# A change to a kernel

A Trainium2 kernel in raw Bass. Each change is traced through the code before it is run; then its result is given, and at the end why.

## The inputs

From the reference program:

~~~python
D_MODEL = 2048
BATCH = 1
SEQ = 256
DEPTH = 1
N_MIXERS = 3
PLE_DIM = 256
NORM_EPS = 1e-6
NEG_INF = -1e30
TINY = 1e-30
Q_BLOCK = 128
N_BUCKETS = 32
BUCKET_MAX_DIST = 2048
N_BIAS_HEADS = 16
LRU_WIDTH = D_MODEL
LRU_BLOCKS = 8
LRU_BLOCK_W = LRU_WIDTH // LRU_BLOCKS
CONV_W = 4
LRU_C = 8.0
DIL_PATTERNS = ((128, 1), (512, 4), (2048, 16))
N_DIL = len(DIL_PATTERNS)
DIL_HEADS = 16
DIL_HEAD_DIM = 64
DIL_WIDTH = DIL_HEADS * DIL_HEAD_DIM
DIL_IN_COLS = N_DIL * 3 * DIL_WIDTH + DIL_WIDTH
NSA_HEADS = 16
NSA_KV_GROUPS = 4
NSA_REP = NSA_HEADS // NSA_KV_GROUPS
NSA_HEAD_DIM = 128
NSA_WIDTH = NSA_HEADS * NSA_HEAD_DIM
NSA_KV_WIDTH = NSA_KV_GROUPS * NSA_HEAD_DIM
CMP_BLOCK = 32
CMP_STRIDE = 16
CMP_HIDDEN = 512
SEL_BLOCK = 64
SEL_TOPK = 16
WIN = 512
SEL_QCHUNK = 16
FORCE_BONUS = 1e4
NSA_SPLITS = (NSA_WIDTH,) + (NSA_KV_WIDTH,) * 6 + (3 * NSA_HEADS, NSA_WIDTH)
NSA_IN_COLS = sum(NSA_SPLITS)
CTX_LEN = 256
GRID_W = 64
D_CONV = D_MODEL // 2
CONV_WIDTH = 31
def setup_inputs(seed=0):
    out = dict(first_inputs(seed))
    for name, value in second_inputs(seed + 1).items():
        if name != "x":
            out[name + "_2"] = value
    return out
def setup_inputs(seed=0):
    import zlib
    import numpy as np
    out = dict(_drawn_inputs(seed))
    spreads = {}
    factors = {'a_b_r': 23.717,
     'a_b_i': 8.0,
     'ctx_2': 8.0,
     'c_ctx_2': 8.0,
     'b_mod_2': 2.765,
     'norm_pre_mix_2': 4.624,
     'norm_post_mix_2': 6.061,
     'norm_pre_mlp_2': 5.13,
     'norm_post_mlp_2': 6.042,
     'conv_dw_b_2': 42.97,
     'conv_ln_g_2': 52.377,
     'conv_ln_b_2': 200.0,
     'hgrn_lb_logits_2': 8.0,
     'hgrn_norm_g_2': 7.763}
    for name, (base, spread) in spreads.items():
        noise = np.random.default_rng([zlib.crc32(name.encode()), seed]).standard_normal(out[name].shape)
        drawn = base * np.exp(spread * noise) if base else spread * noise
        out[name] = jnp.asarray(drawn.astype(out[name].dtype))
    for name, factor in factors.items():
        out[name] = (out[name] * factor).astype(out[name].dtype)
    return out
~~~

## The kernel

This version passes the check below. Parts that the changes do not touch are left out, as marked.

~~~python
from contextlib import ExitStack
import numpy as np
import concourse.bass as bass
from concourse import mybir
F32 = mybir.dt.float32
FR = mybir.dt.float32r
U8 = mybir.dt.uint8
ALU = mybir.AluOpType
ACT = mybir.ActivationFunctionType
AX_X = mybir.AxisListType.X
P = 128
T = 256
D = 2048
# ... lines 14 to 23 stand in the diff
KB = 256
PARAMS = [
    ("norm_pre", 16), ("norm_post", 16), ("conv_w", 64), ("conv_b", 16), ("b_r", 16), ("b_i", 16),
# ... lines 27 to 29 left out
PCOL = {}
_at = 0
for _n, _w in PARAMS:
    PCOL[_n] = _at
# ... lines 34 to 36 left out
class Line:
# ... lines 38 to 46 left out
    def op(self, fn, *waits, inc=True):
        self.queue.append((self.needs(waits), fn, self.sem if inc else None, 1))
        if inc:
            self.n += 1
        return (self.sem, self.n)
    def dma(self, fn, sem, count, *waits):
        self.queue.append((self.needs(waits), fn, sem, 16))
        return (sem, 16 * count)
    def last(self):
        return (self.sem, self.n)
# ... lines 57 to 59 left out
def build(nc, ctx, ins, out):
    def sb(name, shape, dt):
        return ctx.enter_context(nc.sbuf_tensor(name, shape, dt))
# ... lines 63 to 66 left out
    WF = sb("WF", [P, NF, BLK], F32)
    WH = sb("WH", [P, NB, BLK], FR)
    WL = sb("WL", [P, NB, BLK], FR)
    SR = sb("SR", [P, 64 * KB], FR)
# ... lines 71 to 81 stand in the diff
    ring = [sem(f"s_w{i}") for i in range(NF)]
    s_par, s_mk, s_c, s_p, s_keep, s_back, s_out = (
        sem(n) for n in ("s_par", "s_mk", "s_c", "s_p", "s_keep", "s_back", "s_out"))
    s_x = [sem(f"s_x{q}") for q in range(4)]
    def area(at, tiles, t=T):
        a = AR[:, int(at * KB):int(at * KB) + tiles * t]
        return a.rearrange("p (k t) -> p k t", t=t)
# ... lines 89 to 91 left out
    def raw(ap):
        return ap.bitcast(F32)
    def par(name, i=0, n=1):
        return PR[:, PCOL[name] + i:PCOL[name] + i + n]
# ... lines 96 to 100 left out
    RW = AR[0:2, 80 * KB:82 * KB]
    ident = CN[:, 0:128]
    eps = CN[:, 128:129]
    zero_c = CN[:, 129:130]
    bank_free = [[] for _ in range(8)]
# ... lines 106 to 112 stand in the diff
    def issue(i):
        b = blocks[i]
        src = ins[b["name"]][b["index"]][:, b["lo"]:b["lo"] + BLK]
        b["landed"] = sp.dma(lambda e, i=i, src=src: e.dma_start(WF[:, i % NF, :], src),
                             ring[i % NF], i // NF + 1, blocks[i - NF]["freed"] if i >= NF else None)
    def split(i):
# ... lines 119 to 121 left out
        used = taken[k - NB] if k >= NB else None
        hi = act.op(lambda e: e.activation(WH[:, k % NB, :], WF[:, i % NF, :], ACT.Copy), b["landed"], used)
        b["split"] = b["freed"] = dve.op(lambda e: e.tensor_tensor(
            WL[:, k % NB, :], WF[:, i % NF, :], raw(WH[:, k % NB, :]), ALU.subtract), hi, used)
    def mod_close():
        cg = mod_state["open"]
        mod_state["open"] = None
        for v in range(2 if cg < 8 else 1):
# ... lines 130 to 134 left out
            dst = (MOD if v == 0 else MODC)[:, 4 * cg:4 * cg + 4]
# ... lines 136 to 141 left out
    def mod_product(i):
        b = blocks[i]
        cg, kp = divmod(b["index"], 8)
# ... lines 145 to 151 left out
        if kp == 7:
# ... lines 153 to 160 left out
            for v in range(2 if cg < 8 else 1):
                dst = (MOD if v == 0 else MODC)[:, 4 * cg:4 * cg + 4]
# ... lines 163 to 169 left out
    def mod_sum(i):
        b = blocks[i]
        cg, kp = divmod(b["index"], 8)
        if kp == 0 and mod_state["open"] is not None:
            mod_close()
        for x in range(2):
            kt = 2 * kp + x
            w = WF[:, i % NF, 512 * x:512 * x + 512]
            for v in range(2 if cg < 8 else 1):
                c = cf[:, 16 * v + kt:16 * v + kt + 1]
                m = MA[v]
                if kt == 0:
                    d = dve.op(lambda e, w=w, c=c, m=m: e.tensor_scalar(m, w, c, None, ALU.mult), b["landed"], cf_ok,
                               mod_state["free"], mod_state["acc"])
                else:
                    d = dve.op(lambda e, w=w, c=c, m=m: e.scalar_tensor_tensor(m, w, c, m, ALU.mult, ALU.add),
                               b["landed"], (dve.sem, dve.n - (1 if cg < 8 else 0)))
# ... lines 187 to 198 stand in the diff
                    break
                fill -= 1
# ... lines 201 to 207 stand in the diff
            stream["issued"] += 1
    background = []
    def step(n=1):
        for _ in range(n):
            while background:
# ... lines 213 to 248 left out
    def product(g, tiles, moving, ready, first=True, last=True, both=False):
# ... lines 250 to 266 left out
    def linear_pair(S, ready, evacs, between=None, produce=None):
        gs = [next_bank(), next_bank()]
        made = 0
        for h in range(2):
# ... lines 271 to 282 left out
            for k in range(8):
# ... lines 284 to 286 left out
                for n, (b, slot) in enumerate(two):
                    w = [b["split"], ready[8 * h + k], *(bank_free[gs[n]] if h == 0 and k == 0 else ())]
                    wh, wl = WH[:, slot, k * P:k * P + P], WL[:, slot, k * P:k * P + P]
                    hi, lo = S[:, 8 * h + k, 0, :], S[:, 8 * h + k, 1, :]
# ... lines 291 to 305 left out
    def project(j, S, ready, make, between=None, produce=None):
        if isinstance(j, tuple):
            linear_pair(S, ready, [make(x) for x in j], between, produce)
        else:
            linear(S, ready, make(j))
    def linear(S, ready, evac, halves=2):
# ... lines 312 to 318 left out
        bank_free[g] = evac(bank[g][:, 0:T], tok)
    def linear_both(evac):
# ... lines 321 to 324 left out
        for h in range(2):
            begin()
            tok = product(g, [(k * P, 8 * h + k) for k in range(8)], moving,
                          lambda kt: [um_ready[kt], uc_ready[kt]], first=h == 0, last=h == 1, both=True)
            end(tok)
# ... lines 330 to 336 stand in the diff
        for lo in los:
            blocks.append({"name": name, "index": index, "lo": lo})
    def add_pair(kind, name, one, two, fill=()):
        order.append((kind, (one, two)))
# ... lines 341 to 369 stand in the diff
    for j in range(4):
        add("plep", "ple_p", j, (0,))
# ... lines 372 to 380 stand in the diff
    for t in range(24):
        add("i" if t < 8 else "ff" if t < 16 else "fb", "w_in", t)
        add_mod(0 if t < 8 else 3, 160)
    for t in range(24, 32):
        add("q", "w_in", t)
# ... lines 386 to 410 left out
    par_in = None
    sp.dma(lambda e: e.dma_start(PR[:, :], ins["params"]), s_par, 1)
    par_in = sp.dma(lambda e: e.dma_start(CN[:, :], ins["consts"]), s_par, 2)
    XT = area(0, 16)
    xv = ins["xT"].rearrange("p (k t) -> p k t", t=T)
    x_in = [sp.dma(lambda e, q=q: e.dma_start(XT[:, 4 * q:4 * q + 4, :], xv[:, 4 * q:4 * q + 4, :]), s_x[q], 1)
            for q in range(4)]
# ... lines 418 to 468 stand in the diff
        return dve.op(fn, dve.last(), *w)
    chain(lambda e: e.tensor_scalar(nl, lam, -1.0, None, ALU.mult), par_in)
    t = chain(lambda e: e.tensor_tensor(al, nl, lam, ALU.max))
    t = act.op(lambda e: e.activation(el, al, ACT.Exp, scale=-1.0), t)
# ... lines 473 to 496 left out
    lb_tok = chain(lambda e: e.tensor_scalar(oml, lb, -1.0, 1.0, ALU.mult, ALU.add))
    XCf = area(32, 8)
# ... lines 499 to 524 stand in the diff
            yield
# ... lines 526 to 554 stand in the diff
            begin()
            f0 = 4 * g + 2 * b
            for ri in range(2):
                for n in range(2):
# ... lines 559 to 563 left out
                    dst = (RR if ri == 0 else II)[:, ft % 4, :]
                    bias = par("b_r" if ri == 0 else "b_i", ft)
                    a = act.op(lambda e, dst=dst, gk=gk, bias=bias: e.activation(
                        dst, bank[gk][:, 0:T], ACT.Sigmoid, bias=bias), tok, rec_done.get(g - 1))
                    bank_free[gk] = [a]
            end(tok)
        gates_done[g] = tok
        background.append(recurrence(g))
    ys_ready = {}
# ... lines 573 to 584 stand in the diff
                                  h)
        chains.append(rest())
        return [d]
    sq_tok = {}
    def square_in(ft, src, tok):
# ... lines 590 to 601 left out
    def scaled_out(YO, scale, scale_tok, fresh):
        def evac(ft, ps, tok):
            y = YO[:, ft, :]
            act.op(lambda e: e.activation(y, ps, ACT.Copy, scale=scale(ft)), tok, scale_tok(ft), *fresh)
# ... lines 606 to 614 stand in the diff
        return inv_rms(7, T, dst, m, [dve.last()])
    def add_normed(X, YO, rs, rs_tok, k, w=1, *waits):
        d = dve.op(lambda e: e.tensor_tensor(YO[:, k:k + w, :], YO[:, k:k + w, :], rs_b(rs, w), ALU.mult),
                   rs_tok, act.last(), *waits)
# ... lines 619 to 641 stand in the diff
    ds_ready = {}
    x2_tok = {}
    uc_ready, um_ready = [], []
    gsc, gscc, gga, gsf, ggf = (small(16) for _ in range(5))
# ... lines 646 to 656 stand in the diff
    XT2 = area(32, 16)
    UM = split_area(0, 16)
    MID = split_area(32, 16)
    YO2 = area(48, 16)
    MT = area(64, 4)
    SQB = area(72, 8)
# ... lines 663 to 684 stand in the diff
    def totals(Tt):
        return Tt.rearrange("p (n two) -> p n two", two=2)
    def spread(Tt, which, m):
        v = totals(Tt)[:, :, which]
        return bass.AP(tensor=v.tensor, offset=v.offset, ap=[v.ap[0], v.ap[1], [0, m]])
# ... lines 690 to 702 stand in the diff
            k0 = blocks_of(KF, m)[:, :, 0, :]
            k1 = blocks_of(KBk, m)[:, :, 1, :]
# ... lines 705 to 713 left out
                tf, tb = nf, nb
                yield
# ... lines 716 to 722 stand in the diff
                c = slice(h * T + st * P, h * T + st * P + P)
                for x, (src, bk) in enumerate(((flat(Vc), 4), (KF, 4), (KBk, 5))):
                    o = bank[bk][:, (x % 2) * 256 + st * P:(x % 2) * 256 + st * P + P]
                    tt = pe.op(lambda e, o=o, s=src[:, c]: e.transpose(o, s, ident), kdone, par_in,
                               *bank_free[4], *bank_free[5])
# ... lines 728 to 745 left out
    def alternating(X, quad0, m, head):
# ... lines 747 to 750 left out
        return bass.AP(tensor=X.tensor, offset=start, ap=[X.ap[0]] + ap)
    def hgrn_pair(pr):
        h0 = 2 * pr
        KK = AR[:, 40 * KB:44 * KB]
        QQ = AR[:, 44 * KB:48 * KB]
# ... lines 756 to 769 stand in the diff
        dq = dve.op(lambda e: e.tensor_tensor(qb, q, b, ALU.mult))
        d = dve.op(lambda e: e.tensor_tensor(KD, kf, kb, ALU.add), d)
        for h in range(2):
            for st in range(2):
                o = bank[6][:, (2 * h + st) * P:(2 * h + st + 1) * P]
# ... lines 775 to 777 left out
        bank_free[6] = [vt]
# ... lines 779 to 781 left out
        for qd in range(2):
            for h in range(2):
                o = bank[4][:, (2 * qd + h) * P:(2 * qd + h + 1) * P]
                c = slice(h * T + qd * P, h * T + qd * P + P)
                t = pe.op(lambda e, o=o, l=KD[:, c], r=q[:, c]: e.matmul(o, l, r, start=True, stop=True,
                                                                         skip_group_check=True),
# ... lines 788 to 790 left out
        bank_free[4] = [sdiag]
# ... lines 792 to 799 left out
        while m < P:
# ... lines 801 to 806 left out
            for qd in range(2):
                for h in range(2):
# ... lines 809 to 811 left out
                    t = pe.op(lambda e, o=o, l=l, r=r: e.matmul(o, l, r, start=True, stop=True,
                                                                skip_group_check=True),
# ... lines 814 to 839 left out
        for h in range(2):
            lo, hi = slice(h * T, h * T + P), slice(h * T + P, h * T + T)
            o = bank[4][:, h * P:h * P + P]
            pe.op(lambda e, o=o, l=kf[:, lo], r=qf[:, hi]: e.matmul(o, l, r, start=True, stop=True,
                                                                    skip_group_check=True), d, *bank_free[4])
            o = bank[4][:, 256 + h * P:256 + h * P + P]
            t = pe.op(lambda e, o=o, l=kb[:, hi], r=qb[:, lo]: e.matmul(o, l, r, start=True, stop=True,
                                                                        skip_group_check=True))
        so = act.op(lambda e: e.activation(S4[:, 1:3, :], bank[4][:, :].rearrange("p (a x) -> p a x", a=2),
                                           ACT.Copy), t)
        bank_free[4] = [so]
# ... lines 851 to 867 left out
        a2 = act.op(lambda e: e.activation(q, bank[6][:, :], ACT.Copy), t, d)
        bank_free[6] = [a2]
        fwd["o", pr] = a2
        yield
    def readout(pr, ready):
# ... lines 873 to 882 stand in the diff
            d = dve.op(lambda e, h=h, oh=oh: e.scalar_tensor_tensor(
                oh, oh, par("hng", h0 + h), KD[:, h * T:h * T + T], ALU.mult, ALU.mult), rt)
# ... lines 885 to 892 stand in the diff
        d = last
        wcol = lambda j, t: par("dw_w", j * 8 + t)
        for t in range(8):
            u, o = CV[:, t, :], CO[:, t, :]
            d = dve.op(lambda e, t=t, u=u, o=o: e.tensor_scalar(o, u, wcol(15, t), par("dw_b", t), ALU.mult, ALU.add),
                       last)
            offs = [x for x in range(-15, 16) if x] if t < 4 else [x for x in range(-3, 4) if x]
            for n, x in enumerate(offs):
                if t < 4:
                    u3, o3 = (z.rearrange("p (r w) -> p r w", w=64) for z in (u, o))
                    src = u3[:, :, max(x, 0):64 + min(x, 0)]
                    dst = o3[:, :, max(-x, 0):64 + min(-x, 0)]
                else:
                    src = u[:, 64 * max(x, 0):T + 64 * min(x, 0)]
                    dst = o[:, 64 * max(-x, 0):T + 64 * min(-x, 0)]
# ... lines 908 to 912 left out
        ACC2, MU = SQ[0], SQ[1]
        r = dve.op(lambda e: e.tensor_reduce(ACC2, CO.rearrange("p k t -> p t k"), AX_X, ALU.add), d, act.last(),
                   pool.last())
# ... lines 916 to 923 stand in the diff
        a = act.op(lambda e: e.activation(CV, CO, ACT.Square), d)
        r = dve.op(lambda e: e.tensor_reduce(ACC2, CV.rearrange("p k t -> p t k"), AX_X, ALU.add), a)
# ... lines 926 to 933 stand in the diff
            d = dve.op(lambda e, t=t: e.tensor_scalar(CO[:, t, :], CO[:, t, :], par("ln_g", t), par("ln_b", t),
                                                      ALU.mult, ALU.add), d)
        a = act.op(lambda e: e.activation(CV, CO, ACT.Sigmoid), d)
        yield
        fwd["co"] = dve.op(lambda e: e.tensor_tensor(CO, CO, CV, ALU.mult), a)
# ... lines 939 to 950 stand in the diff
            toks["vc"][t] = act.op(lambda e: e.activation(Vc[:, t, :], pc, ACT.Copy), tok, *phase)
            return [toks["vc"][t]]
        return evac
    def evac_f(t, X, C, kx, kc, dcol):
# ... lines 955 to 977 left out
    def times_sigmoid(dst, key, t, before):
        def evac(ps, tok):
# ... lines 980 to 987 left out
            chains.append(rest())
            return [a]
        return evac
    phase = []
# ... lines 992 to 1004 stand in the diff
            gates(j)
        elif kind == "gate":
            if j - 16 not in h_tok:
# ... lines 1008 to 1035 left out
        elif kind == "pleg":
            def make_ds(k):
                if k % 2:
                    return
                d = add_normed(XT, YO, RSTD[0], r1, k, 2)
                a = act.op(lambda e: e.activation(DS[:, k:k + 2, 0, :], XT[:, k:k + 2, :], ACT.Copy), d,
                           *after_c, *(after_p if k == 14 else ()))
                ds_ready[k] = ds_ready[k + 1] = dve.op(lambda e: e.tensor_tensor(
# ... lines 1044 to 1050 stand in the diff
                        d = dve.op(lambda e: e.tensor_tensor(s, s, PP[:, j, :], ALU.mult), a, pp_tok[j])
                        x2_tok[j] = dve.op(lambda e: e.tensor_tensor(XT[:, j, :], XT[:, j, :], s, ALU.add), d)
                        square_in(j, XT[:, j, :], x2_tok[j])
# ... lines 1054 to 1059 left out
            project(j, DS, ds_ready, pleg_evac, produce=make_ds)
            if first:
                after_n = [dve.last(), act.last(), *after_c]
            if j == 5:
# ... lines 1064 to 1070 stand in the diff
                x3_done = [dve.last(), act.last()]
                phase = [pe.last(), dve.last(), act.last(), pool.last()]
            def cv_evac(j):
                def evac(ps, tok):
                    t = j - 40
# ... lines 1076 to 1089 stand in the diff
        elif kind == "i":
            if first:
                finish()
                background.append(conv_branch())
# ... lines 1094 to 1164 left out
        elif kind == "mlp1":
            if first:
# ... lines 1167 to 1169 left out
                d0 = dve.op(lambda e: e.scalar_tensor_tensor(gsf, MOD[:, 64:80], 1.0, par("npl", 0, 16), ALU.add,
                                                             ALU.mult), *mods_done(12, 20))
                dead = [pe.last(), dve.last()]
                for k in range(0, KT, 4):
                    d = add_normed(XT2, YO1, RSTD[0], r4, k, 4, back)
                    q = SQB[:, k % 8:k % 8 + 4, :]
                    a = act.op(lambda e, k=k, q=q: e.activation(q, XT2[:, k:k + 4, :], ACT.Square), d, *dead,
                               sq_tok.get(("b", k - 8)))
                    if k == 12:
# ... lines 1179 to 1185 stand in the diff
                fresh = [pe.last(), dve.last()]
            q = (j[0] if isinstance(j, tuple) else j) // 16
# ... lines 1188 to 1190 left out
            def mlp1_evac(j):
                def evac(ps, tok, m=j % 16, dead=dead, mid_ready=mid_ready):
                    r, r2 = MT[:, m % 2, :], MT[:, 2 + m % 2, :]
                    a0 = act.op(lambda e: e.activation(r, ps, ACT.Relu), tok, mid_ready.get(m - 2), *dead)
                    def rest():
                        yield
                        d = dve.op(lambda e: e.tensor_tensor(r2, r, r, ALU.mult), a0)
                        a = act.op(lambda e: e.activation(MID[:, m, 0, :], r2, ACT.Copy), d)
                        yield
                        mid_ready[m] = dve.op(lambda e: e.tensor_tensor(MID[:, m, 1, :], r2, raw(MID[:, m, 0, :]),
                                                                        ALU.subtract), a)
# ... lines 1202 to 1208 stand in the diff
            if first:
                y2_tok = {}
                dead = [pe.last(), dve.last()]
            def mlp2_evac(ps, tok):
# ... lines 1213 to 1221 left out
    d0 = dve.op(lambda e: e.tensor_tensor(ggf, MOD[:, 80:96], par("nql", 0, 16), ALU.mult), *mods_done(20, 24))
    r6 = stat(RSTD[0])
    ov = out.rearrange("p (k t) -> p k t", t=T)
# ... lines 1225 to 1292 left out
        "w_in": tiles(a["w_in_2"][0], P),
# ... lines 1294 to 1309 left out
~~~

## The check

Each version is built for the chip and then run in the instruction-level simulator with its race detector on. The run must end, and the outputs must be finite and agree with the reference within bounds. A version can fail by a data race, a semaphore race, a deadlock, NaN or inf, wrong values, a read of memory that it has not written, or a refusal by the build. The simulator fills memory that was never written with NaN and refuses most reads of bytes that still belong to an earlier tile. The race detector takes semaphore waits and drains, with what follows from them, as order. Queue order serves between TensorE's matmuls and transposes, except in the row-tile case below; on another engine it does not order a compute instruction's write after an earlier compute instruction's read, whatever the distance. It also counts as data races, when nothing orders them, two engines on one PSUM bank and 32-partition quadrant, reads included; two matmuls from different row tiles of one tiling mode into one bank and quadrant; and two Pool instructions in which different Q7 cores both read or both write the same 16 partitions, the cores being counted from each operand's start partition. A wait on an engine's compute instruction covers its earlier compute instructions. Most reads of SBUF or PSUM bytes last written under another tensor's name are refused, padding included.

## Change 1, to the kernel above

~~~diff
--- before.py
+++ after.py
@@ -14,10 +14,10 @@
 KT = D // P
 BLK = 1024
 NF = 4
-NB = 3
+NB = 4
 LA = 2
 GBANKS = 4
-STRIDE_A = 4
+STRIDE_A = 2
 STRIDE_X = 4
 STRIDE_Q = 3
 STRIDE_H = 4
@@ -71,11 +71,11 @@
     PR = sb("PR", [P, NPARAM], F32)
     CN = sb("CN", [P, NCONST], F32)
     MK = sb("MK", [P, 7, P], U8)
-    ONES = sb("ONES", [P, 3, P], F32)
+    ONES = sb("ONES", [P, P], F32)
     MOD = sb("MOD", [P, 96], F32)
     MODC = sb("MODC", [P, 32], F32)
     SM = sb("SM", [P, 384], F32)
-    AR = sb("AR", [P, 95 * KB], F32)
+    AR = sb("AR", [P, 89 * KB], F32)
     bank = [ctx.enter_context(nc.psum_tensor(f"bank{i}", [P, 512], F32)) for i in range(8)]
     DR = nc.dram_tensor("x_kept", (P, KT * T), F32, kind="Internal").ap()
     pe, act, dve, pool, sp = (Line(sem(n)) for n in ("s_pe", "s_act", "s_dve", "s_pool", "s_sp"))
@@ -106,7 +106,7 @@
     blocks = []
     stream = {"issued": 0, "ready": 0, "at": 0, "bank": 0, "split": 0, "used": 0}
     taken = []
-    MA = [AR[:, 93 * KB:95 * KB], AR[:, 86 * KB:88 * KB]]
+    MA = [AR[:, 87 * KB:89 * KB], AR[:, 62 * KB:64 * KB]]
     mod_state = {"acc": None, "open": None, "free": None, "row": None}
     mod_tok = {}
     rate = {"stride": STRIDE_A, "since": 0}
@@ -187,12 +187,12 @@
         mod_state["acc"] = b["freed"] = d
         if kp == 7:
             mod_state["open"], mod_state["closing"] = cg, d
-    def prepare(fill=0):
+    def prepare(fill=0, ahead=LA):
         n = len(blocks)
-        while stream["ready"] < n and (stream["split"] <= stream["used"] + LA or fill):
+        while stream["ready"] < n and (stream["split"] <= stream["used"] + ahead or fill):
             i = stream["ready"]
             b = blocks[i]
-            if b["name"] != "mod" and stream["split"] > stream["used"] + LA:
+            if b["name"] != "mod" and stream["split"] > stream["used"] + ahead:
                 break
             if b.get("fill"):
                 if not fill:
@@ -201,7 +201,7 @@
             while stream["issued"] < min(i + NF, n):
                 issue(stream["issued"])
                 stream["issued"] += 1
-            (split if b["name"] != "mod" else mod_product if b.get("fill") else mod_sum)(i)
+            (split if b["name"] != "mod" else mod_product if b.get("pe") else mod_sum)(i)
             stream["ready"] += 1
         while stream["issued"] < min(stream["ready"] + NF, n):
             issue(stream["issued"])
@@ -330,7 +330,7 @@
             tick()
         bank_free[g] = evac(bank[g][:, 0:T], bank[g][:, T:2 * T], tok)
     order = []
-    filled = (0, 1, 20, 21)
+    filled = (0, 1, 2, 3, 8, 20, 21)
     mods = [i for i in range(192) if i // 8 not in filled]
     def add(kind, name, index, los=(0, BLK), arg=None):
         order.append((kind, index if arg is None else arg))
@@ -341,29 +341,35 @@
         for lo in (0, BLK):
             for index in (one, two):
                 blocks.append({"name": name, "index": index, "lo": lo})
-            if lo == 0:
+            if lo == (0 if kind == "xb" else BLK):
                 add_fill(*fill)
     def add_mod(n, until):
         for _ in range(n):
             if mods and mods[0] < until:
                 blocks.append({"name": "mod", "index": mods.pop(0), "lo": 0})
+    spread_out = [i for i in range(192) if i // 8 in (2, 3)]
+    def add_spread():
+        if spread_out:
+            blocks.append({"name": "mod", "index": spread_out.pop(0), "lo": 0, "pe": True})
     def add_fill(*groups):
         for cg in groups:
             for kp in range(8):
-                blocks.append({"name": "mod", "index": 8 * cg + kp, "lo": 0, "fill": True})
+                blocks.append({"name": "mod", "index": 8 * cg + kp, "lo": 0, "pe": True, "fill": True})
     add_pair("xb", "a_in", 0, 1, (0,))
     for j in range(1, 8):
         for n in range(2):
             add("xb", "a_in", 2 * j + n)
-        add_mod(j % 2, 64)
+            if j > 1 or n:
+                add_spread()
         if j % 2 == 0 and j >= 2:
             add("gates", "a_gates", j // 2 - 1)
     for j in range(16):
         add("gate", "a_in", 16 + j)
         if j == 1:
             add("gates", "a_gates", 3)
-        if j % 4:
-            add_mod(1, 64)
+        add_spread()
+        add_mod(int(j % 2 or j == 14), 64)
+    assert not spread_out
     for j in range(16):
         add("aout", "a_out", j)
         add_mod(1, 64)
@@ -372,9 +378,9 @@
     add_pair("pleg", "ple_g", 0, 1, (1,))
     for j in range(2, 16):
         add("pleg", "ple_g", j)
-        add_mod(1, 64)
-    add_mod(64, 64)
-    add_pair("cv", "w_in", 40, 41)
+        add_mod(j % 2, 64)
+    assert mods[0] >= 64
+    add_pair("cv", "w_in", 40, 41, (8,))
     for t in range(42, 56):
         add("cv" if t < 48 else "cg", "w_in", t)
         add_mod(1, 160)
@@ -418,51 +424,71 @@
     while stream["issued"] < NF:
         issue(stream["issued"])
         stream["issued"] += 1
-    MF = area(80, 4).rearrange("p k t -> p (k t)")[:, 0:7 * P].rearrange("p (l t) -> p l t", t=P)
-    PT = area(84, 2)
+    MF = area(64, 4).rearrange("p k t -> p (k t)")[:, 0:7 * P].rearrange("p (l t) -> p l t", t=P)
+    PT = area(56, 2)
     late = {}
     def load_late():
-        t = sp.dma(lambda e: e.dma_start(MF, ins["masks"]), s_mk, 1)
-        late["p"] = sp.dma(lambda e: e.dma_start(PT, ins["pT"].rearrange("p (k t) -> p k t", t=T)), s_p, 1)
+        t = sp.dma(lambda e: e.dma_start(MF, ins["masks"]), s_mk, 1, rx_tok)
+        late["p"] = sp.dma(lambda e: e.dma_start(PT, ins["pT"].rearrange("p (k t) -> p k t", t=T)), s_p, 1,
+                           ux_ready[-1])
         late["mk"] = dve.op(lambda e: e.tensor_copy(MK[:, :, :], MF), t)
     CT = area(24, 16)
     c_in = []
     def load_ctx(*waits):
         c_in.append(sp.dma(lambda e: e.dma_start(CT, ins["ctxT"].rearrange("p (k t) -> p k t", t=T)), s_c, 1, *waits))
-    for i, v in enumerate((1.0 / D, 1.0 / 1024, 1.0 / 128)):
-        ones_ok = pool.op(lambda e, i=i, v=v: e.memset(ONES[:, i, :], v))
-    TMP = 88
+    ones_ok = pool.op(lambda e: e.memset(ONES[:, :], 1.0))
+    TMP = 82
     SQ = [area(TMP, 1)[:, 0, :], area(TMP + 1, 1)[:, 0, :]]
     ACC = area(TMP + 2, 1)[:, 0, :]
     RSTD = [area(TMP + 3, 1)[:, 0, :], area(TMP + 4, 1)[:, 0, :]]
-    def inv_rms(g, cols, dst, tok, free=()):
-        a = act.op(lambda e: e.activation(dst, bank[g][:, 0:cols], ACT.Sqrt, bias=eps), tok, par_in, *free)
+    def inv_rms(g, cols, dst, tok, free=(), n=D):
+        a = act.op(lambda e: e.activation(dst, bank[g][:, 0:cols], ACT.Sqrt, bias=eps, scale=1.0 / n), tok, par_in, *free)
         bank_free[g] = [a]
         return dve.op(lambda e: e.reciprocal(dst, dst), a)
-    def mean_of(g, which, src, tok, cols=T):
-        return pe.op(lambda e: e.matmul(bank[g][:, 0:cols], ONES[:, which, :], src, start=True, stop=True,
+    def sum_of(g, src, tok, cols=T):
+        return pe.op(lambda e: e.matmul(bank[g][:, 0:cols], ONES[:, :], src, start=True, stop=True,
                                         skip_group_check=True), tok, ones_ok, *bank_free[g])
+    lows = []
+    def normed(S, X, gain, sh, rs, rs_tok, m_tok, ready, fresh, k, tmp):
+        t = tmp[:, k % 3, :]
+        d = dve.op(lambda e: e.scalar_tensor_tensor(t, X[:, k, :], gain[:, k:k + 1], rs, ALU.mult, ALU.mult),
+                   rs_tok, m_tok, ready[k - 3] if k >= 3 else None, *fresh)
+        if sh is None:
+            a = act.op(lambda e: e.activation(S[:, k, 0, :], t, ACT.Copy), d, *fresh)
+        else:
+            a = act.op(lambda e: e.activation(S[:, k, 0, :], t, ACT.Identity, bias=sh(k)), d, *fresh)
+        def low():
+            if sh is None:
+                ready.append(dve.op(lambda e: e.tensor_tensor(S[:, k, 1, :], t, raw(S[:, k, 0, :]), ALU.subtract), a))
+            else:
+                ready.append(dve.op(lambda e: e.scalar_tensor_tensor(
+                    S[:, k, 1, :], t, sh(k), raw(S[:, k, 0, :]), ALU.add, ALU.subtract), a))
+        if k:
+            lows.pop()()
+        lows.append(low)
+        if k == KT - 1:
+            lows.pop()()
     UX = split_area(0, 16)
     UC = split_area(32, 16)
     BIG = area(64, 16)
-    rx = []
-    def mean_square_x():
-        a = act.op(lambda e: e.activation(BIG, XT, ACT.Square), *x_in)
-        r = dve.op(lambda e: e.tensor_reduce(ACC, BIG.rearrange("p k t -> p t k"), AX_X, ALU.add), a)
-        m = mean_of(7, 0, ACC, r)
-        rx.append(inv_rms(7, T, RX, m))
     cs = small(32)
     cf = small(32)
     a = act.op(lambda e: e.activation(cs, PR[:, PCOL["c"]:PCOL["c"] + 32], ACT.Sigmoid), par_in)
     cf_ok = dve.op(lambda e: e.tensor_tensor(cf, cs, PR[:, PCOL["c"]:PCOL["c"] + 32], ALU.mult), a)
     ux_ready = []
-    for k in range(KT):
-        a = act.op(lambda e, k=k: e.activation(UX[:, k, 0, :], XT[:, k, :], ACT.Copy, scale=par("norm_pre", k)),
-                   x_in[k // 4], par_in)
-        ux_ready.append(dve.op(lambda e, k=k: e.scalar_tensor_tensor(
-            UX[:, k, 1, :], XT[:, k, :], par("norm_pre", k), raw(UX[:, k, 0, :]), ALU.mult, ALU.subtract),
-            a, par_in))
-    RX = RSTD[0]
+    RX = RSTD[1]
+    PARTS = area(TMP, 4)
+    for q in range(4):
+        a = act.op(lambda e, q=q: e.activation(BIG[:, 4 * q:4 * q + 4, :], XT[:, 4 * q:4 * q + 4, :], ACT.Square),
+                   x_in[q])
+        r = dve.op(lambda e, q=q: e.tensor_reduce(
+            PARTS[:, q, :], BIG[:, 4 * q:4 * q + 4, :].rearrange("p k t -> p t k"), AX_X, ALU.add), a)
+        m = pe.op(lambda e, q=q: e.matmul(bank[7][:, 0:T], ONES[:, :], PARTS[:, q, :], start=q == 0, stop=q == 3,
+                                          skip_group_check=True), r, ones_ok)
+    rx_tok = inv_rms(7, T, RX, m)
+    def make_ux(k):
+        normed(UX, XT, PR[:, PCOL["norm_pre"]:PCOL["norm_pre"] + 16], None, RX, rx_tok, par_in, ux_ready, x_in, k,
+               area(56, 3))
     lam = par("lam", 0, 16)
     nl, al, el, sl, s2, ql, nsp, psp = (small(16) for _ in range(8))
     def chain(fn, *w):
@@ -499,26 +525,21 @@
     XCs = split_area(32, 8)
     RR, II, AA, T2 = area(40, 4), area(44, 4), area(48, 4), area(52, 4)
     H = area(16, 16)
-    XB = area(56, 2)
     GT = area(58, 4)
     YS = split_area(32, 16)
     gates_done = {}
     xc_ready = {}
-    xb_done = {}
     h_tok = {}
     rec_done = {}
     def conv4(ft, ps, tok):
-        xb = XB[:, ft % 2, :]
         xc = XCf[:, ft % 8, :]
-        a = dve.op(lambda e: e.tensor_tensor(xb, ps, RX, ALU.mult), tok, rx[0], xb_done.get(ft - 2))
         wcol = lambda j: par("conv_w", j * 16 + ft)
-        d = dve.op(lambda e: e.tensor_scalar(xc, xb, wcol(3), par("conv_b", ft), ALU.mult, ALU.add), a,
+        d = act.op(lambda e: e.activation(xc, ps, ACT.Identity, scale=wcol(3), bias=par("conv_b", ft)), tok, par_in,
                    xc_ready.get(ft - 8), rec_done.get(ft // 4 - 2))
         for j in (2, 1, 0):
             s = 3 - j
             d = dve.op(lambda e, j=j, s=s: e.scalar_tensor_tensor(
-                xc[:, s:], xb[:, 0:T - s], wcol(j), xc[:, s:], ALU.mult, ALU.add), d)
-        xb_done[ft] = d
+                xc[:, s:], ps[:, 0:T - s], wcol(j), xc[:, s:], ALU.mult, ALU.add), d)
         def rest():
             yield
             h = act.op(lambda e: e.activation(XCs[:, ft % 8, 0, :], xc, ACT.Copy), d, gates_done.get(ft // 4 - 2))
@@ -526,29 +547,39 @@
             xc_ready[ft] = dve.op(lambda e: e.tensor_tensor(XCs[:, ft % 8, 1, :], xc, raw(XCs[:, ft % 8, 0, :]),
                                                             ALU.subtract), h)
         chains.append(rest())
-        return [a]
+        return [d]
     def recurrence(g):
-        fts = [4 * g + k for k in range(4)]
-        for k, ft in enumerate(fts):
-            act.op(lambda e, k=k, ft=ft: e.activation(AA[:, k, :], RR[:, k, :], ACT.Exp, scale=nsp[:, ft:ft + 1]),
+        c0 = 4 * (g % 2)
+        squared = {}
+        def decay(k):
+            ft = 4 * g + k
+            act.op(lambda e: e.activation(AA[:, k, :], RR[:, k, :], ACT.Exp, scale=nsp[:, ft:ft + 1]),
                    act.last(), sp_tok, rec_done.get(g - 1))
-        for k, ft in enumerate(fts):
-            a = act.op(lambda e, k=k, ft=ft: e.activation(RR[:, k, :], RR[:, k, :], ACT.Tanh,
-                                                          scale=psp[:, ft:ft + 1]))
-        yield
-        c0 = 4 * (g % 2)
-        d0 = dve.op(lambda e: e.tensor_tensor(T2, AA, AA, ALU.mult), a)
-        d = dve.op(lambda e: e.scalar_tensor_tensor(RR, T2, 1.0, RR, ALU.add, ALU.mult), d0)
+            act.op(lambda e: e.activation(RR[:, k, :], RR[:, k, :], ACT.Tanh, scale=psp[:, ft:ft + 1]))
+            squared[k] = act.op(lambda e: e.activation(T2[:, k, :], AA[:, k, :], ACT.Square))
+        yield
+        for k in range(4):
+            decay(k)
+            if k:
+                yield
+                d = dve.op(lambda e, k=k - 1: e.tensor_tensor(II[:, k, :], II[:, k, :], XCf[:, c0 + k, :], ALU.mult),
+                           squared[k - 1])
+                d = dve.op(lambda e, k=k - 1: e.scalar_tensor_tensor(RR[:, k, :], T2[:, k, :], 1.0, RR[:, k, :],
+                                                                     ALU.add, ALU.mult))
+            yield
+        d = dve.op(lambda e: e.tensor_tensor(II[:, 3, :], II[:, 3, :], XCf[:, c0 + 3, :], ALU.mult), squared[3])
+        d = dve.op(lambda e: e.scalar_tensor_tensor(RR[:, 3, :], T2[:, 3, :], 1.0, RR[:, 3, :], ALU.add, ALU.mult))
+        yield
         s = act.op(lambda e: e.activation(T2, RR, ACT.Sqrt), d)
         yield
-        d = dve.op(lambda e: e.tensor_tensor(II, II, XCf[:, c0:c0 + 4, :], ALU.mult), a)
-        d = dve.op(lambda e: e.tensor_tensor(II, II, T2, ALU.mult), d, s)
-        yield
-        for k, ft in enumerate(fts):
-            d2 = dve.op(lambda e, k=k, ft=ft: e.tensor_tensor_scan(H[:, ft, :], AA[:, k, :], II[:, k, :], 0.0,
-                                                                   ALU.mult, ALU.add), d)
-            h_tok[ft] = d2
-        rec_done[g] = d2
+        yield
+        for k in range(4):
+            ft = 4 * g + k
+            d = dve.op(lambda e, k=k: e.tensor_tensor(II[:, k, :], II[:, k, :], T2[:, k, :], ALU.mult), s, d)
+            d = h_tok[ft] = dve.op(lambda e, k=k, ft=ft: e.tensor_tensor_scan(
+                H[:, ft, :], AA[:, k, :], II[:, k, :], 0.0, ALU.mult, ALU.add), d)
+            yield
+        rec_done[g] = d
         yield
     def gates(g):
         for b in range(2):
@@ -573,12 +604,11 @@
     def gate_evac(ft, ps, tok):
         z, s = GT[:, ft % 2, :], GT[:, 2 + ft % 2, :]
         prev = ys_ready.get(ft - 2)
-        d = dve.op(lambda e: e.tensor_tensor(z, ps, RX, ALU.mult), tok, rx[0], prev)
-        a = act.op(lambda e: e.activation(s, z, ACT.Sigmoid), d, prev)
+        a = act.op(lambda e: e.activation(s, ps, ACT.Sigmoid), tok, prev)
+        d = dve.op(lambda e: e.tensor_tensor(z, ps, H[:, ft, :], ALU.mult), a, prev, h_tok[ft])
         def rest():
             yield
-            d2 = dve.op(lambda e: e.tensor_tensor(z, z, s, ALU.mult), a)
-            d2 = dve.op(lambda e: e.tensor_tensor(z, z, H[:, ft, :], ALU.mult), d2, h_tok[ft])
+            d2 = dve.op(lambda e: e.tensor_tensor(z, z, s, ALU.mult), d)
             h = act.op(lambda e: e.activation(YS[:, ft, 0, :], z, ACT.Copy), d2, gates_done[2 if ft < 4 else 3])
             yield
             ys_ready[ft] = dve.op(lambda e: e.tensor_tensor(YS[:, ft, 1, :], z, raw(YS[:, ft, 0, :]), ALU.subtract),
@@ -606,9 +636,9 @@
             return [square_in(ft, ps, tok)]
         return evac
     def stat(dst):
-        pe.op(lambda e: e.matmul(bank[7][:, 0:T], ONES[:, 0, :], ACC, start=True, stop=False, skip_group_check=True),
+        pe.op(lambda e: e.matmul(bank[7][:, 0:T], ONES[:, :], ACC, start=True, stop=False, skip_group_check=True),
               sq_tok["acc"], ones_ok, *bank_free[7])
-        m = pe.op(lambda e: e.matmul(bank[7][:, 0:T], ONES[:, 0, :], SQ[1], start=False, stop=True,
+        m = pe.op(lambda e: e.matmul(bank[7][:, 0:T], ONES[:, :], SQ[1], start=False, stop=True,
                                      skip_group_check=True), sq_tok["last"])
         for k in (13, 14):
             sq_tok[k] = m
@@ -619,23 +649,9 @@
         return dve.op(lambda e: e.tensor_tensor(X[:, k:k + w, :], X[:, k:k + w, :], YO[:, k:k + w, :], ALU.add), d)
     def rs_b(rs, w):
         return bass.AP(tensor=rs.tensor, offset=rs.offset, ap=[rs.ap[0], [0, w], [1, T]])
-    lows = []
-    def modulated(S, X, gsc, sh, rs, rs_tok, m_tok, ready, fresh, k, tmp):
-        t = tmp[:, k % 3, :]
-        d = dve.op(lambda e: e.scalar_tensor_tensor(t, X[:, k, :], gsc[:, k:k + 1], rs, ALU.mult, ALU.mult),
-                   rs_tok, m_tok, ready[k - 3] if k >= 3 else None, *fresh)
-        a = act.op(lambda e: e.activation(S[:, k, 0, :], t, ACT.Identity, bias=sh(k)), d, *fresh)
-        def low():
-            ready.append(dve.op(lambda e: e.scalar_tensor_tensor(S[:, k, 1, :], t, sh(k), raw(S[:, k, 0, :]), ALU.add,
-                                                                 ALU.subtract), a))
-        if k:
-            lows.pop()()
-        lows.append(low)
-        if k == KT - 1:
-            lows.pop()()
     YO = area(32, 16)
     DS = split_area(0, 16)
-    PP = area(48, 16)
+    PP = area(64, 16)
     PS = split_area(28, 2)
     plep_ready = []
     pp_tok = {}
@@ -646,11 +662,11 @@
     RC = RSTD[1]
     Vx, Fx, Bx, Qx, Gx = area(0, 8), area(8, 8), area(16, 8), area(24, 8), area(32, 8)
     Vc, Fc, Bc = area(40, 8), area(48, 8), area(56, 8)
-    S0 = AR[:, 64 * KB:72 * KB].rearrange("p (h d v) -> p h d v", h=8, d=2)
-    CV, CO = area(72, 8), area(80, 8)
+    S0 = AR[:, 58 * KB:66 * KB].rearrange("p (h d v) -> p h d v", h=8, d=2)
+    CV, CO = area(66, 8), area(74, 8)
     CS = split_area(32, 8)
     OH = split_area(48, 8)
-    Y1 = area(72, 16)
+    Y1 = area(66, 16)
     YH = area(0, 16)
     YS2 = split_area(32, 16)
     YO1 = area(16, 16)
@@ -663,22 +679,27 @@
     fwd = {}
     toks = {k: {} for k in ("v", "f", "b", "q", "g", "vc", "fc", "bc", "cv", "yh", "y1")}
     def prepare_ctx():
-        sq = area(0, 16)
-        a = act.op(lambda e: e.activation(sq, CT, ACT.Square), c_in[0], kept)
-        yield
-        r = dve.op(lambda e: e.tensor_reduce(ACC, sq.rearrange("p k t -> p t k"), AX_X, ALU.add),
-                   a, pe.last(), act.last(), pool.last())
-        yield
-        yield
-        m = mean_of(7, 0, ACC, r)
+        sq = area(48, 16)
+        for q in range(0, KT, 4):
+            a = act.op(lambda e, q=q: e.activation(sq[:, q:q + 4, :], CT[:, q:q + 4, :], ACT.Square), c_in[0])
+            yield
+            if q:
+                d = dve.op(lambda e, q=q: e.tensor_tensor(sq[:, 0:4, :], sq[:, 0:4, :], sq[:, q:q + 4, :], ALU.add),
+                           a, dve.last())
+                yield
+        yield
+        yield
+        for n in range(4):
+            m = pe.op(lambda e, n=n: e.matmul(bank[7][:, 0:T], ONES[:, :], sq[:, n, :], start=n == 0, stop=n == 3,
+                                              skip_group_check=True), d, *bank_free[7])
         rt = inv_rms(7, T, RC, m)
-        fwd["sq"] = r
+        fwd["sq"] = m
         yield
         d = dve.op(lambda e: e.scalar_tensor_tensor(gscc, MODC[:, 16:32], 1.0, par("npm", 0, 16), ALU.add, ALU.mult),
                    *mods_done(0, 8))
         free = [pe.last(), dve.last()]
         for k in range(KT):
-            modulated(UC, CT, gscc, lambda k: MODC[:, k:k + 1], RC, rt, d, uc_ready, free, k, area(45, 3))
+            normed(UC, CT, gscc, lambda k: MODC[:, k:k + 1], RC, rt, d, uc_ready, free, k, area(45, 3))
             yield
     def blocks_of(X, m):
         return X.rearrange("p (n two m) -> p n two m", two=2, m=m)
@@ -690,13 +711,13 @@
     def flat(X):
         return X.rearrange("p k t -> p (k t)")
     def ctx_states():
-        KF, KBk = flat(area(72, 8)), flat(area(80, 8))
+        KF, KBk = flat(area(66, 8)), flat(area(74, 8))
         tf, tb = flat(Fc), flat(Bc)
         every = [toks["fc"][7], toks["bc"][7], toks["vc"][7], pe.last(), act.last(), dve.last()]
         for K_, f_ in ((KF, tf), (KBk, tb)):
             d = dve.op(lambda e, K_=K_, f_=f_: e.tensor_scalar(K_, f_, -1.0, 1.0, ALU.mult, ALU.add), *every)
             yield
-        spare = [(AR[:, 64 * KB:68 * KB], AR[:, 68 * KB:72 * KB]), (AR[:, 48 * KB:50 * KB], AR[:, 56 * KB:58 * KB])]
+        spare = [(AR[:, 32 * KB:36 * KB], AR[:, 36 * KB:40 * KB]), (AR[:, 48 * KB:50 * KB], AR[:, 56 * KB:58 * KB])]
         m = 1
         n = 0
         while m < T:
@@ -716,7 +737,7 @@
         kdone = d
         yield
         yield
-        TK = [AR[:, 50 * KB:53 * KB], AR[:, 58 * KB:61 * KB]]
+        TK = [AR[:, 50 * KB:53 * KB], AR[:, 53 * KB:56 * KB]]
         s_tok = {}
         for h in range(8):
             for st in range(2):
@@ -756,14 +777,14 @@
         KD = AR[:, 48 * KB:50 * KB]
         S = AR[:, 50 * KB:54 * KB]
         TT = AR[:, 54 * KB:58 * KB]
-        XK = [AR[:, 58 * KB:60 * KB], AR[:, 60 * KB:62 * KB]]
+        XK = [AR[:, (TMP + 2) * KB:(TMP + 4) * KB], KD]
         q = flat(Qx[:, h0:h0 + 2, :])
         v = flat(Vx[:, h0:h0 + 2, :])
         f = flat(Fx[:, h0:h0 + 2, :])
         b = flat(Bx[:, h0:h0 + 2, :])
         kf, kb = KK[:, 0:512], KK[:, 512:1024]
         qf, qb = QQ[:, 512:1024], QQ[:, 0:512]
-        start = [toks["q"][7], toks["f"][7], toks["b"][7], toks["v"][7], fwd["s0"], pe.last()]
+        start = [toks["q"][7], toks["f"][7], toks["b"][7], toks["v"][7], fwd["s0"], fwd.get(("o", pr - 1))]
         d = dve.op(lambda e: e.tensor_scalar(kf, f, -1.0, 1.0, ALU.mult, ALU.add), *start)
         d = dve.op(lambda e: e.tensor_scalar(kb, b, -1.0, 1.0, ALU.mult, ALU.add))
         dve.op(lambda e: e.tensor_tensor(qf, q, f, ALU.mult))
@@ -873,10 +894,11 @@
         h0 = 2 * pr
         KD = AR[:, (40 + 2 * (pr % 2)) * KB:(42 + 2 * (pr % 2)) * KB]
         ov = flat(Qx[:, h0:h0 + 2, :])
-        a = act.op(lambda e: e.activation(KD, ov, ACT.Square), fwd["o", pr], fwd["o", 3], dve.last(), pe.last())
-        yield
-        m_ = mean_of(7, 2, KD, a, 512)
-        rt = inv_rms(7, 512, KD, m_)
+        a = act.op(lambda e: e.activation(KD, ov, ACT.Square), fwd["o", pr], fwd["o", 3],
+                   fwd.get(("r", pr - 2)))
+        yield
+        m_ = sum_of(7, KD, a, 512)
+        rt = inv_rms(7, 512, KD, m_, n=P)
         yield
         for h in range(2):
             oh = ov[:, h * T:h * T + T]
@@ -885,8 +907,8 @@
         d = dve.op(lambda e: e.tensor_tensor(ov, ov, flat(Gx[:, h0:h0 + 2, :]), ALU.mult), d, toks["g"][7])
         for h in range(h0, h0 + 2):
             a = act.op(lambda e, h=h: e.activation(OH[:, h, 0, :], Qx[:, h, :], ACT.Copy), d)
-            ready[h] = dve.op(lambda e, h=h: e.tensor_tensor(OH[:, h, 1, :], Qx[:, h, :], raw(OH[:, h, 0, :]),
-                                                             ALU.subtract), a)
+            fwd["r", pr] = ready[h] = dve.op(lambda e, h=h: e.tensor_tensor(
+                OH[:, h, 1, :], Qx[:, h, :], raw(OH[:, h, 0, :]), ALU.subtract), a)
         yield
     def conv_branch():
         last = toks["cv"][15]
@@ -916,8 +938,8 @@
         yield
         yield
         yield
-        m = mean_of(7, 1, ACC2, r)
-        a = act.op(lambda e: e.activation(MU, bank[7][:, 0:T], ACT.Copy), m, pool.last(), dve.last())
+        m = sum_of(7, ACC2, r)
+        a = act.op(lambda e: e.activation(MU, bank[7][:, 0:T], ACT.Copy, scale=1.0 / 1024), m, pool.last(), dve.last())
         bank_free[7] = [a]
         yield
         d = dve.op(lambda e: e.tensor_tensor(CO, CO, rs_b(MU, 8), ALU.subtract), a)
@@ -926,8 +948,8 @@
         yield
         yield
         yield
-        m = mean_of(7, 1, ACC2, r)
-        rt = inv_rms(7, T, MU, m)
+        m = sum_of(7, ACC2, r)
+        rt = inv_rms(7, T, MU, m, n=1024)
         yield
         d = dve.op(lambda e: e.tensor_tensor(CO, CO, rs_b(MU, 8), ALU.mult), rt)
         for t in range(8):
@@ -939,12 +961,16 @@
         yield
     def conv_split():
         ready = {}
+        free = pe.last()
+        for _ in range(4):
+            yield
         for t in range(8):
-            a = act.op(lambda e, t=t: e.activation(CS[:, t, 0, :], CO[:, t, :], ACT.Copy), fwd["co"], pe.last())
+            a = act.op(lambda e, t=t: e.activation(CS[:, t, 0, :], CO[:, t, :], ACT.Copy), fwd["co"], free)
             ready[t] = dve.op(lambda e, t=t: e.tensor_tensor(CS[:, t, 1, :], CO[:, t, :], raw(CS[:, t, 0, :]),
                                                              ALU.subtract), a)
+            if t % 2:
+                yield
         fwd["cs"] = ready
-        yield
     def evac_v(t):
         def evac(px, pc, tok):
             toks["v"][t] = act.op(lambda e: e.activation(Vx[:, t, :], px, ACT.Copy), tok, *phase)
@@ -992,13 +1018,15 @@
     seen = set()
     for kind, j in order:
         first = kind not in seen
+        if isinstance(j, tuple) and kind != "mlp2":
+            prepare(ahead=NB - 1)
         if first or (kind == "mlp2" and j[1] == 0):
             settle()
         seen.add(kind)
         if kind == "xb":
             if first:
                 prepare(fill=8)
-            project(j, UX, ux_ready, lambda j: lambda ps, tok: conv4(j, ps, tok), mean_square_x)
+            project(j, UX, ux_ready, lambda j: lambda ps, tok: conv4(j, ps, tok), produce=make_ux)
             if j == 12:
                 load_late()
         elif kind == "gates":
@@ -1044,7 +1072,7 @@
                     DS[:, k:k + 2, 1, :], XT[:, k:k + 2, :], raw(DS[:, k:k + 2, 0, :]), ALU.subtract), a)
             def pleg_evac(j):
                 def evac(ps, tok):
-                    s = area(82 + j % 2, 1)[:, 0, :]
+                    s = area(58 + j % 2, 1)[:, 0, :]
                     a = act.op(lambda e: e.activation(s, ps, ACT.Sigmoid), tok, x2_tok.get(j - 2))
                     def rest():
                         yield
@@ -1064,7 +1092,9 @@
                 load_ctx(*after_n)
         elif kind == "cv":
             if first:
+                prepare(fill=2)
                 r3 = stat(RSTD[0])
+                prepare(fill=6)
                 d = dve.op(lambda e: e.scalar_tensor_tensor(gsc, MOD[:, 16:32], 1.0, par("npm", 0, 16), ALU.add,
                                                             ALU.mult), *mods_done(0, 8))
                 fresh = [pe.last(), act.last(), d]
@@ -1076,14 +1106,14 @@
                     toks["cv"][t] = act.op(lambda e: e.activation(CV[:, t, :], ps, ACT.Copy), tok, *phase)
                     return [toks["cv"][t]]
                 return evac
-            project(j, UX, um_ready, cv_evac, produce=lambda k: modulated(
+            project(j, UX, um_ready, cv_evac, produce=lambda k: normed(
                 UX, XT, gsc, lambda k: MOD[:, k:k + 1], RSTD[0], r3, d, um_ready, fresh, k, area(42, 3)))
             if first:
-                modulated_x = dve.last()
+                normed_x = dve.last()
                 rate["stride"] = STRIDE_X
             if j == 42:
                 kept = sp.dma(lambda e: e.dma_start(DR.rearrange("p (k t) -> p k t", t=T), XT), s_keep, 1, *x3_done)
-                kept_all = [kept, modulated_x]
+                kept_all = [kept, normed_x]
                 background.append(prepare_ctx())
         elif kind == "cg":
             linear(UX, um_ready, times_sigmoid(CV[:, j - 48, :], "cv", j - 40, lambda t: toks["cv"][t - 8]))
@@ -1179,7 +1209,7 @@
                         prepare(fill=9)
                     for n in range(4):
                         m = sq_tok["b", k] = pe.op(lambda e, q=q, n=n, k=k: e.matmul(
-                            bank[7][:, 0:T], ONES[:, 0, :], q[:, n, :], start=k + n == 0, stop=k + n == 15,
+                            bank[7][:, 0:T], ONES[:, :], q[:, n, :], start=k + n == 0, stop=k + n == 15,
                             skip_group_check=True), a, *bank_free[7])
                 r5 = inv_rms(7, T, RSTD[1], m, [dve.last()])
                 u2_ready = []
@@ -1202,7 +1232,7 @@
                     chains.append(rest())
                     return [a0]
                 return evac
-            project(j, UM, u2_ready, mlp1_evac, produce=lambda k: modulated(
+            project(j, UM, u2_ready, mlp1_evac, produce=lambda k: normed(
                 UM, XT2, gsf, lambda k: MOD[:, 48 + k:49 + k], RSTD[1], r5, d0, u2_ready, fresh, k, area(68, 3)))
         elif kind == "mlp2":
             q, t = j
~~~

### Trace

1. The hunks, in order.
- NB 3→4, STRIDE_A 4→2.
- ONES becomes one [P,P] tile of 1.0. AR shrinks from 95 to 89 units of 1 KiB.
- MA moves to AR 87:89 and 62:64.
- `prepare` gains `ahead`, and mod blocks are routed by "pe".
- Groups 2, 3 and 8 leave the DVE path. Groups 2 and 3 are spread and group 8 is a fill.
- MF→64, PT→56, TMP→82. `inv_rms` takes a scale, and `mean_of` becomes `sum_of`.
- `normed` replaces `modulated` and also makes UX. The x statistic is taken in four parts.
- `conv4`, `recurrence` and `gate_evac` are rewritten.
- PP→64, S0→58, CV/CO/Y1→66/74/66.
- `prepare_ctx` squares into 48..64. The first pair of spares of `ctx_states` goes to 32..40, TK[1] to 53.
- XK moves onto 84..86 and KD. The waits of `hgrn_pair` and `readout` are narrowed.
- `conv_split` yields more. The pleg scratch moves to 58/59.

2. Space, in bytes per partition. WF 16384, WH 16384, WL 16384, SR 65536, AR 91136, ONES 512, MK 896, MOD 384, MODC 128 and SM 1536 add to 209280. The old sum of the same tensors was 208256, so growth is 1024. The Trainium skill's page "SBUF — State Buffer" gives about 208 KiB usable, which leaves about 3,550 for PR and CN. CN is at least 130 columns (520 bytes). NPARAM is not printed. The printed names plus the evident ones come to roughly 690 columns, about 2760 bytes. It seems to fit, narrowly, and stays a small risk.

3. Split slots. With `ahead=3` the loop runs while split <= used+3, so the largest k is used+3, and `taken[k - NB]` is taken[used-1], which exists. A pair puts four blocks first, then the fills (`lo == (0 if kind == "xb" else BLK)`). `prepare(ahead=NB - 1)` splits all four, so `prepare(fill=2)` and `prepare(fill=6)` reach group 8's eight blocks. For xb the fills sit after two blocks and `prepare(fill=8)` takes all eight. No starvation shows.

4. Mod accounting. Sums below 64 are groups 4..7, 32 blocks. The gate phase gives 9 (odd j, and 14), aout 16, and pleg j=3,5,..,15 gives 7, so 32 in all. `assert mods[0] >= 64` holds, since the next is 72. Spread: 1 in j=1, 12 in j=2..7, and three more at gates 0, 1 and 2 make 16; `assert not spread_out` holds. Could a `mod_close` fall inside a spread product group? The only sum before the sixteenth spread block is group 4's kp 0 after gate 1, and it has no earlier summed group to close. That closes.

5. The x statistic. PARTS is 82..86 and RX is unit 86, so they are disjoint. Four matmuls into bank 7 run start at q=0 and stop at q=3, each after its reduce. Sqrt takes scale 1/2048, with the sum spread over all partitions by ones. The calls in `readout` and `conv_branch` carry n=P and n=1024, and MU has scale 1/1024. Printed `stat` and mlp1 matmuls use the new ONES shape. The values agree.

6. UX. `normed` with sh None writes t = x·g·rs, the high part, and low = t − high. At k=3 `ready` holds indices 0 and 1, and ready[0] is read; at k=15 ready[12] exists. Temporaries are 56..59. PT's DMA waits on `ux_ready[-1]`, and MF's DMA on `rx_tok`, which follows all reads of BIG. GT's unit 58 is written on DVE after h_tok, later than those reads.

7. `conv4` now reads PSUM with ACT, then three DVE operations wait on it in a chain. Returning [d] frees the bank after both engines. Scale and bias are [128,1] operands, which ScalarE allows. Each DVE instruction has one PSUM tensor. `gate_evac` reads ps on ACT, then on DVE after `a`, and returns [d]. h_tok must exist when emitted; the guard `if j - 16 not in h_tok` stands before it, its body unprinted.

8. `recurrence` has 16 yields. Does rec_done[0] exist when `conv4(8)` asks for it? gates(0) follows tile 5. If each tile ticks sixteen times, stride 2 gives 8 steps a tile and 24 by the end of tile 8, more than 16. Tile 12 against rec_done[1] is the same. `tick` is unprinted.

9. Inside `decay`, Exp reads RR[k], Tanh overwrites it, and Square reads AA[k] two instructions after Exp wrote it, with no wait. Is this unordered? By the plain reading of the check, Tanh writes after an unwaited read. The version above already has Exp k=3 then Tanh k=3 on RR[3] without a wait, and passes, so whether `Line` supplies something is in unprinted lines 38 to 46. The AA read after write is new, with one ACT instruction between. The skill's page "VectorE: DVE Perf Modes" measures stale same-engine reads for adjacent instructions and says one intervening DVE op removes them; its ScalarE case is only an accumulator output. This stays an open suspicion. The DVE part waits on `squared[k]`, after Tanh and Exp.

10. Final recurrence part: Sqrt waits on the last DVE; II·T2 waits `s, d`; the scan waits d. rec_done[g] is the last scan. Ordered.

11. Moved regions. PP 64..80 follows MF, whose copy is on DVE well before. The context squares at 48..64 cross MA[1] at 62..64: ACT has by then waited on UX's `normed`, whose DVE input waits `mods_done(0, 8)`, so the closes are past. S0 58..66 crosses Bc 56..64, but level 0 empties Bc into 36..40 and S0 follows the transposes after `kdone`. TK 50:53 and 53:56 miss each other.

12. Spares 32..40 now share bytes with Gx. The tree is eight levels, starting after fb, and q gives eight tiles before g if g follows q. Once PE has issued the transposes waiting on `kdone`, later g products inherit that order. The order of g stands in unprinted lines; nothing printed breaks it.

13. XK[0] at 84..86 covers ACC and RSTD[0], idle then; RC is 86. XK[1] is KD, read by the diagonal matmuls. Its writers are unprinted, so whether they follow `sdiag` cannot be read. `fwd.get(("o", pr - 1))` is an ACT copy after that pair's last PE and DVE work, so KK, QQ, S and TT are free. `readout` reuses its KD after `("r", pr-2)`, a DVE result past the PE read.

14. Tail regions: Y1 66..82 crosses MT and the mlp1 temporaries at 68..71, and `fresh` and `dead` cover PE and DVE. RW 80:82 crosses CO and Y1 as a region, but its fills at cv precede CO, and BIG and PP end at 80.

15. Weighing: no certain fault is found. Ranked doubts are a data race at Square after Exp on ACT, then KD serving as XK[1], then the narrow space. The riskiest new access with a printed closure is the context square over MA[1], closed by `*mods_done(0, 8)`. The counts in step 4 fit exactly. The forecast is that the version passes, with a race as the main alternative.

Verdict before the run: it passes the check (chance of passing: 70 in 100).

### Result

The version failed with a data race.

~~~text
RaceCondition: Single-core race (core 0)
READ(AR) without proper synchronization with prior op WRITE(AR) which is Activation instruction #63, but this READ is only synchronized with Activation instructions through #62.
Prior Instruction I-18703 : ACT Activation wait:S[s_act]>=62 out=[dt.float32@AR_set+12288:[[22784, 128], [1, 256]]] in=[dt.float32@AR_set+10240:[[22784, 128], [1, 256]], 0, dt.float32@SM_set+160:[[384, 128], [1, 1]], 0] func=ActivationFunctionType.Exp  update:S[s_act]++1
Current Instruction I-18705 : ACT Activation out=[dt.float32@AR_set+13312:[[22784, 128], [1, 256]]] in=[dt.float32@AR_set+12288:[[22784, 128], [1, 256]], 0, 1, 0] func=ActivationFunctionType.Square  update:S[s_act]++1
~~~

## Trying a fix

Step 9 of the trace suspected this access. Activation #63, I-18703, is the Exp writing AA[0]; I-18705 is the Square reading it. Square inherits only Exp's own wait, `S[s_act]>=62`. One completion wait at Tanh orders both followers.

~~~diff
--- before.py
+++ after.py
@@ -556,5 +556,5 @@
             act.op(lambda e: e.activation(AA[:, k, :], RR[:, k, :], ACT.Exp, scale=nsp[:, ft:ft + 1]),
                    act.last(), sp_tok, rec_done.get(g - 1))
-            act.op(lambda e: e.activation(RR[:, k, :], RR[:, k, :], ACT.Tanh, scale=psp[:, ft:ft + 1]))
+            act.op(lambda e: e.activation(RR[:, k, :], RR[:, k, :], ACT.Tanh, scale=psp[:, ft:ft + 1]), act.last())
             squared[k] = act.op(lambda e: e.activation(T2[:, k, :], AA[:, k, :], ACT.Square))
         yield
~~~

At Tanh, `act.last()` names the Exp just queued, so Tanh's overwrite of RR and the following Square's read of AA both come after its completion. No count or space changes, and waiting on an earlier instruction adds no cycle. The DVE part already waits on `squared`. The remaining risk is a hidden second fault, chiefly in the unprinted writers of XK[1], which now shares KD, or in the moved regions. Chance of passing: 72 in 100.

The patched version passed the check.

The run confirms that a wait at the Tanh removes the reported race and that no other fault stops the check; the version was not run on a chip. The patch cures the fault, since the Square inherits the order after the Exp. It also holds the Tanh behind the Exp, which the report did not ask for but the stated rule on writes after reads does.

## Why change 1 failed

The rule comes from the check: only semaphore waits or drains, with what follows from them, order a read after a write on ScalarE. Queue position and one instruction between do not.

In the passing kernel AA was squared on DVE, `d0 = dve.op(... T2, AA, AA ..., a)`. There `a` is the last Tanh, and a wait on it covers every Exp.

Harm on a chip is unclear. The Trainium skill's page "VectorE: DVE Perf Modes" measures stale adjacent same-engine reads, and for ScalarE only an accumulator output used as `scale`. A Tanh between two ScalarE operations is not that case.

The trace in hindsight. Step 9 met the pair and left it open: "so whether `Line` supplies something is in unprinted lines 38 to 46". The printed `op` queues `self.needs(waits)`, called with the waits the caller passes; the body of `needs` is left out. The neighbouring Exp passes `act.last()` by hand, which would be pointless if waits on the same engine were added automatically.

The step also weighed the pair beside the Exp-then-Tanh write after read on RR, which the passing kernel had for k=3. A write after a read that goes unreported says nothing about a read after a write. The patched version puts a wait there too, so its run does not show whether that access needed one. The one-intervening-operation measurement is on DVE and does not bind the detector.

Step 15 then said "no certain fault is found", though nothing printed orders this pair. Its other two doubts, KD serving as `XK[1]` and the narrow space, stand unchanged in the patched version, which passes. The byte sums, mod counts and 16 yields recount correctly.

To carry over. When work moves from DVE to ScalarE beside its producer, the cross-engine wait that ordered it disappears. Check that the new same-engine read is ordered by a drain or by a wait covering the write, its own or one inherited from an instruction between; the instruction between is not enough by itself.
